# A change to a kernel

A Trainium2 kernel in Tile. Each change is traced through the code before it is run; then its result is given, and at the end why.

## The inputs

From the reference program:

~~~python
D_MODEL = 2048
BATCH = 1
SEQ = 256
DEPTH = 1
HEAD_DIM = 128
N_HEADS_A = 8
N_HEADS_B = 8
MIX_WIDTH = (N_HEADS_A + N_HEADS_B) * HEAD_DIM
KV_RANK = 256
IDX_HEADS = 16
IDX_DIM = 64
TOPK_MAX = 256
N_BUCKETS = 32
MAX_DISTANCE = 128
D_FF = 5632
CONV_WIDTH = 3
Q_BLOCK = 128
EPS = 1e-6
COL_SIZES = (
    N_HEADS_A * HEAD_DIM,
    KV_RANK,
    IDX_HEADS * IDX_DIM,
    IDX_DIM,
    IDX_HEADS,
    N_HEADS_B * HEAD_DIM,
    N_HEADS_B * HEAD_DIM,
    N_HEADS_B * HEAD_DIM,
    N_HEADS_B,
)
D_IN = sum(COL_SIZES)
kernel_name = 'hymba_dsa_fox_convffn_layer'
_drawn_inputs = setup_inputs
def setup_inputs(seed: int = 0) -> dict:
    key = jax.random.key(seed)
    ks = jax.random.split(key, 15)
    f32 = jnp.float32
    n = lambda k, s: jax.random.normal(k, s, f32)
    return {
        'x': n(ks[0], (BATCH, SEQ, D_MODEL)),
        'w_in': n(ks[1], (DEPTH, D_MODEL, D_IN)) * D_MODEL ** -0.5,
        'kv_norm_g': 1.0 + 0.02 * n(ks[2], (DEPTH, KV_RANK)),
        'w_uk': n(ks[3], (DEPTH, N_HEADS_A, HEAD_DIM, KV_RANK)) * KV_RANK ** -0.5,
        'w_uv': n(ks[4], (DEPTH, N_HEADS_A, KV_RANK, HEAD_DIM)) * KV_RANK ** -0.5,
        't5_table': 0.5 * n(ks[5], (N_BUCKETS, N_HEADS_A)),
        'fgate_b': 3.0 + 0.1 * n(ks[6], (DEPTH, N_HEADS_B)),
        'w_o': n(ks[7], (DEPTH, MIX_WIDTH, D_MODEL)) * MIX_WIDTH ** -0.5,
        'norm1_g': 1.0 + 0.02 * n(ks[8], (DEPTH, D_MODEL)),
        'norm2_g': 1.0 + 0.02 * n(ks[9], (DEPTH, D_MODEL)),
        'w_up': n(ks[10], (DEPTH, D_MODEL, 2 * D_FF)) * D_MODEL ** -0.5,
        'conv_w': 0.5 * n(ks[11], (DEPTH, CONV_WIDTH, 2 * D_FF)),
        'conv_b': 0.02 * n(ks[12], (DEPTH, 2 * D_FF)),
        'w_down': n(ks[13], (DEPTH, D_FF, D_MODEL)) * D_FF ** -0.5,
        'final_g': 1.0 + 0.02 * n(ks[14], (D_MODEL,)),
    }
def setup_inputs(seed=0):
    import zlib
    import numpy as np
    out = dict(_drawn_inputs(seed))
    spreads = {}
    factors = {'kv_norm_g': 8.0, 'fgate_b': 35.696, 'norm2_g': 4.828, 'conv_b': 4.455, 'final_g': 7.749}
    for name, (base, spread) in spreads.items():
        noise = np.random.default_rng([zlib.crc32(name.encode()), seed]).standard_normal(out[name].shape)
        drawn = base * np.exp(spread * noise) if base else spread * noise
        out[name] = __import__('jax').numpy.asarray(drawn.astype(out[name].dtype))
    for name, factor in factors.items():
        out[name] = (out[name] * factor).astype(out[name].dtype)
    return out
~~~

## The kernel

This version passes the check below. Lines that stand in the diff are not repeated here, as marked.

~~~python
import math
from contextlib import ExitStack
import numpy as np
import concourse.bass as bass
import concourse.tile as tile
from concourse import mybir
from concourse._compat import with_exitstack
from concourse.masks import make_identity
F32 = mybir.dt.float32
F32R = mybir.dt.float32r
AF = mybir.ActivationFunctionType
ALU = mybir.AluOpType
T = 256
DM = 2048
KT = DM // 128
FF = 5632
FT = FF // 128
EPS = 1e-6
BIG = 1e30
HEADS = 8
# ... lines 21 to 26 stand in the diff
          out: bass.AP):
    nc = tc.nc
    pe, act, dve, pool = nc.tensor, nc.scalar, nc.vector, nc.gpsimd
    PSUM = bass.MemoryType.PSUM
    const = ctx.enter_context(tc.tile_pool(name="const", bufs=1))
    wpool = ctx.enter_context(tc.tile_pool(name="weights", bufs=3))
    tmp = ctx.enter_context(tc.tile_pool(name="tmp", bufs=2))
    psa = ctx.enter_context(tc.tile_pool(name="psa", bufs=3, space=PSUM))
    psb = ctx.enter_context(tc.tile_pool(name="psb", bufs=5, space=PSUM))
    dram = ctx.enter_context(tc.tile_pool(name="dram", bufs=1, space=bass.MemoryType.DRAM))
# ... lines 37 to 51 stand in the diff
            dve.tensor_sub(l, src, f32(h))
# ... lines 53 to 112 stand in the diff
        ps = psb.tile([128, 512], F32, name="att")
        for tt in range(2):
# ... lines 115 to 121 stand in the diff
        with ExitStack() as actx:
# ... lines 123 to 160 stand in the diff
            nc.scalar.dma_start(f32(kx)[64:128, :, 1], f32(kx)[0:64, :, 0])
# ... lines 162 to 215 stand in the diff
                    dv = d[:, :2 * nk].rearrange("p (a k) -> p a k", a=2)
                    ts = slice(tt * 128, tt * 128 + 128)
# ... lines 218 to 224 stand in the diff
                        w = tm[:, tt, 64 + 2 * i + a:65 + 2 * i + a]
                        r = rl[:, a * nk:a * nk + nk]
                        if i == 0 and a == 0:
# ... lines 228 to 256 stand in the diff
                for tt in range(2):
                    ts = slice(tt * 128, tt * 128 + 128)
                    o = lg[:, tt * T:tt * T + T]
                    pe.matmul(o, q[:, 0, ts], k[:, 0], start=True, stop=False)
                    pe.matmul(o, q[:, 0, ts], k[:, 1], start=False, stop=False)
                    pe.matmul(o, q[:, 1, ts], k[:, 0], start=False, stop=True)
                p = ap2.tile([128, 384], F32, name="p")
                st = ap2.tile([128, 8], F32, name="st")
                for i, (o, n, w) in enumerate(((256, 256, 0), (0, 128, 256))):
                    pv = p[:, w:w + n]
                    dve.tensor_tensor_reduce(out=pv, in0=lg[:, o:o + n], in1=comb[:, w:w + n], op0=ALU.add,
                                             op1=ALU.min, scale=-1.0, scalar=3e38, accum_out=st[:, i:i + 1])
                    act.activation(pv, pv, AF.Exp, bias=st[:, i:i + 1], scale=-1.0,
                                   accum_out=st[:, 2 + i:3 + i])
# ... lines 271 to 282 stand in the diff
                    for a, b in ((0, ph), (0, pl_), (1, ph)):
                        pe.matmul(o[:, :T], v[:, a, kt, col:col + 128], b[:, w:w + 256],
# ... lines 285 to 290 stand in the diff
                for half in range(2):
                    for q_, (wh, wl) in enumerate(load(win[nxt + half], 2048)):
                        for j in range(4):
                            k = half * 8 + q_ * 4 + j
                            c = slice(j * 256, j * 256 + 256)
                            for tt in range(2):
                                ts = slice(tt * 128, tt * 128 + 128)
                                a = accs[tt][:, 0]
# ... lines 299 to 317 stand in the diff
                    pe.matmul(nk[:, :T], sel, nhl[:, 1], start=False, stop=True)
                    cb = ap2.tile([128, 384], F32, name="comb")
                    for tt, w, n in ((1, 0, 256), (0, 256, 128)):
# ... lines 321 to 369 stand in the diff
            act.activation(ssq if first else q, x, AF.Square)
# ... lines 371 to 384 stand in the diff
            pool.memset(u[:, 0:2], 0.0)
        for i in range(FT):
# ... lines 387 to 397 stand in the diff
                for j in (1, 0):
                    dve.scalar_tensor_tensor(c, u[:, j:j + T], vt[:, CW + 3 * f + j:CW + 3 * f + j + 1], c,
                                             op0=ALU.mult, op1=ALU.add)
                cs.append(c)
# ... lines 402 to 417 stand in the diff
    nf = np.maximum(n, 1).astype(np.float32)
    large = ex + (np.log(nf / np.float32(ex)) / np.float32(math.log(MAXD / ex))
                  * np.float32(NB - ex)).astype(np.int32)
    return np.where(n < ex, n, np.minimum(large, NB - 1))
def _layout(i):
    f = lambda n: np.asarray(i[n])
    asc = np.ascontiguousarray
    def tiles(w, n):
        k, c = w.shape
        return asc(w.reshape(k // 128, 128, c // n, n).transpose(2, 1, 0, 3).reshape(c // n, 128, k // 128 * n))
    def cols(v):
        return v.reshape(-1, 128).T
    w = f("w_in")[0]
    cut = np.cumsum([1024, 256, 1024, 64, 16, 1024, 1024, 1024])
    aq, akv, aiq, aik, aiw, bq, bk, bv, bf = np.split(w, cut, axis=1)
    misc = np.zeros((DM, 128), np.float32)
# ... lines 434 to 440 stand in the diff
    win = asc(np.concatenate(parts))
    uk = f("w_uk")[0].reshape(4, 2, 128, 2, 128).transpose(0, 4, 3, 1, 2)
    uv = f("w_uv")[0].reshape(4, 2, 2, 128, 128).transpose(0, 3, 2, 1, 4)
    wkv = asc(np.stack([uk, uv], axis=2).reshape(4, 128, 1024))
    wo = f("w_o")[0]
    wo = tiles(np.concatenate([wo[1024:], wo[:1024]]), 128)
    def pairs(a):
        s = a.shape[:-1]
        return np.swapaxes(a.reshape(s + (2, FT, 128)), -3, -2).reshape(s + (2 * FF,))
    wup = tiles(pairs(f("w_up")[0]), 128)
    wdn = tiles(f("w_down")[0], 128)
    vec = np.zeros((128, NVEC), np.float32)
    vec[:, G1:G1 + 16], vec[:, G2:G2 + 16], vec[:, GF:GF + 16] = (
        cols(f("norm1_g")[0]), cols(f("norm2_g")[0]), cols(f("final_g")))
    vec[:, KVG:KVG + 2] = cols(f("kv_norm_g")[0])
    vec[96:104, FB] = f("fgate_b")[0]
    vec[:, CW:CW + 264] = pairs(f("conv_w")[0]).reshape(3, 88, 128).transpose(2, 1, 0).reshape(128, 264)
    vec[:, CB:CB + 88] = cols(pairs(f("conv_b")[0]))
    dist = np.maximum(255 - np.arange(384), 0)
    onehot = (np.arange(NB)[:, None] == _bucket(dist)[None]).astype(np.float32)
    xT = asc(f("x")[0].T.reshape(KT, 128, T).transpose(1, 0, 2))
    return {"xT": xT, "vec": vec, "onehot": onehot, "table": asc(f("t5_table")), "win": win, "wkv": wkv,
            "wo": wo, "wup": wup, "wdn": wdn}
def kernel(**inputs):
    import concourse.bacc as _bacc
    import concourse.tile as _tile
    from concourse.bass_utils import run_bass_kernel_spmd as _run
    arrays = _layout(inputs)
    nc = _bacc.Bacc("TRN2", target_bir_lowering=False, num_devices=1)
    args = [nc.dram_tensor(n, a.shape, mybir.dt.from_np(a.dtype), kind="ExternalInput").ap()
            for n, a in arrays.items()]
    args.append(nc.dram_tensor("out", (128, KT, T), F32, kind="ExternalOutput").ap())
    with _tile.TileContext(nc) as tc:
        layer(tc, *args)
    r = _run(nc, [arrays], core_ids=[0])
    got = r.results[0]["out"]
    return np.ascontiguousarray(got.transpose(2, 1, 0).reshape(1, T, DM))
~~~

## The check

Each version is built for the chip and then run in the instruction-level simulator with its race detector on. The run must end, and the outputs must be finite and agree with the reference within bounds. A version can fail by a data race, a semaphore race, a deadlock, NaN or inf, wrong values, a read of memory that it has not written, or a refusal by the build. The simulator fills memory that was never written with NaN and refuses most reads of bytes that still belong to an earlier tile. Tile gives a tile its slot at its first write; tiles of one tag take their slots in the order in which the code first writes them, while other ready work may be reordered; a deadlock over slots is found when the kernel is built. The race detector takes semaphore waits and drains, with what follows from them, as order. Queue order serves between TensorE's matmuls and transposes, except in the row-tile case below; on another engine it does not order a compute instruction's write after an earlier compute instruction's read, whatever the distance. It also counts as data races, when nothing orders them, two engines on one PSUM bank and 32-partition quadrant, reads included; two matmuls from different row tiles of one tiling mode into one bank and quadrant; and two Pool instructions in which different Q7 cores both read or both write the same 16 partitions, the cores being counted from each operand's start partition. A wait on an engine's compute instruction covers its earlier compute instructions. Most reads of SBUF or PSUM bytes last written under another tensor's name are refused, padding included.

## Change 1, to the kernel above

~~~diff
--- before.py
+++ after.py
@@ -21,6 +21,9 @@
 NB, MAXD = 32, 128
 G1, G2, GF, KVG, FB, CW, CB = 0, 16, 32, 48, 50, 51, 51 + 264
 NVEC = CB + 88
+NG = CW
+WB = 4
+L_QK, L_SM, L_TP = 2600, 3200, 1900
 @with_exitstack
 def layer(ctx: ExitStack, tc: tile.TileContext, xT: bass.AP, vec: bass.AP, onehot: bass.AP,
           table: bass.AP, win: bass.AP, wkv: bass.AP, wo: bass.AP, wup: bass.AP, wdn: bass.AP,
@@ -37,15 +40,12 @@
     def f32(ap):
         return ap.bitcast(F32)
     vt = const.tile([128, NVEC], F32, name="vt")
-    nc.scalar.dma_start(vt, vec)
+    nc.scalar.dma_start(vt[:, :NG], vec[:, :NG])
     x_sb = const.tile([128, KT, T], F32, name="x_sb")
-    for c in range(4):
-        nc.sync.dma_start(x_sb[:, 4 * c:4 * c + 4], xT[:, 4 * c:4 * c + 4])
     xg = const.tile([128, KT, 2, T], F32R, name="xg")
     ident = const.tile([128, 128], F32, name="ident")
-    make_identity(nc, ident)
     ones = const.tile([128, 2], F32, name="ones")
-    dve.memset(ones, 1.0)
+    mhalf = const.tile([128, 2], F32, name="mhalf")
     def split(h, l, src, scale=None):
         if scale is None:
             act.activation(h, src, AF.Copy)
@@ -53,60 +53,82 @@
         else:
             act.activation(h, src, AF.Copy, scale=scale)
             dve.scalar_tensor_tensor(l, src, scale, f32(h), op0=ALU.mult, op1=ALU.subtract)
+    clock = [0.0]
+    queue = []
+    def step(job):
+        try:
+            job[0] = clock[0] + next(job[1])
+        except StopIteration:
+            queue.remove(job)
+    def tick(ns):
+        clock[0] += ns
+        for job in list(queue):
+            if job in queue and job[0] <= clock[0]:
+                step(job)
+    def later(gen, lag):
+        job = [clock[0] + lag, gen]
+        queue.append(job)
+        return job
+    def finish(*jobs):
+        for job in jobs or list(queue):
+            while job in queue:
+                step(job)
+    def halves(raw, n):
+        for o in range(0, n, 1024):
+            m = min(1024, n - o)
+            wh = wpool.tile([128, 1024], F32R, name="wh", bufs=WB)
+            wl = wpool.tile([128, 1024], F32R, name="wl", bufs=WB)
+            split(wh[:, :m], wl[:, :m], raw[:, o:o + m])
+            yield wh, wl
     def load(src, n):
         raw = wpool.tile([128, 2048], F32, name="raw")
         nc.sync.dma_start(raw[:, :n], src)
-        parts = []
-        for o in range(0, n, 1024):
-            m = min(1024, n - o)
-            wh = wpool.tile([128, 1024], F32R, name="wh")
-            wl = wpool.tile([128, 1024], F32R, name="wl")
-            split(wh[:, :m], wl[:, :m], raw[:, o:o + m])
-            parts.append((wh, wl))
-        return parts
+        return list(halves(raw, n))
+    def mac(acc, wh, wl, r, first, last):
+        pe.matmul(acc, wh, r, start=first, stop=False, skip_group_check=True)
+        pe.matmul(acc[:, 0], wl, r[:, 0], start=False, stop=last, skip_group_check=True)
+    def evict(acc):
+        t = tmp.tile([128, T], F32, name="ev_t")
+        act.activation(t, acc[:, 1], AF.Copy)
+        return acc[:, 0], t
     def proj(srcs, rhs):
         acc = psa.tile([128, 2, T], F32, name="acc")
         n = sum(s.shape[-1] for s in srcs) // 128
         k = 0
         for s in srcs:
             for wh, wl in load(s, s.shape[-1]):
-                for j in range(8):
-                    if k == n:
-                        break
-                    r = rhs(k)
+                for j in range(min(8, n - k)):
                     c = slice(j * 128, j * 128 + 128)
-                    pe.matmul(acc, wh[:, c], r, start=(k == 0), stop=False, skip_group_check=True)
-                    pe.matmul(acc[:, 0], wl[:, c], r[:, 0], start=False, stop=(k == n - 1),
-                              skip_group_check=True)
+                    mac(acc, wh[:, c], wl[:, c], rhs(k), k == 0, k == n - 1)
                     k += 1
-        t = tmp.tile([128, T], F32, name="ev_t")
-        act.activation(t, acc[:, 1], AF.Copy)
-        return acc[:, 0], t
+                    tick(325)
+        return evict(acc)
     def xrhs(k):
         return xg[:, k]
-    def proj_in(i, scale=None):
-        a, t = proj([win[i]], xrhs)
+    def scaled(ev, scale=None):
+        a, t = ev
         u = tmp.tile([128, T], F32, name="ev_u", bufs=3)
         dve.tensor_add(u, a, t)
         if scale is not None:
             pool.tensor_mul(u, u, scale)
         return u
-    def token_scale(sqsum, width):
+    def proj_in(i, scale=None):
+        return scaled(proj([win[i]], xrhs), scale)
+    def token_scale(sqsums, width):
         ps = psb.tile([128, 512], F32, name="att")
         for tt in range(2):
-            pe.matmul(ps[:, tt:tt + 1], sqsum[:, tt * 128:tt * 128 + 128], ones[:, 0:1],
-                      start=True, stop=True)
+            for n, q in enumerate(sqsums):
+                pe.matmul(ps[:, tt:tt + 1], q[:, tt * 128:tt * 128 + 128], ones[:, 0:1],
+                          start=(n == 0), stop=(n == len(sqsums) - 1))
         v = tmp.tile([128, 2], F32, name="ts_v")
         dve.tensor_scalar(v, ps[:, 0:2], 1.0 / width, EPS, op0=ALU.mult, op1=ALU.add)
-        s = tmp.tile([128, 2], F32, name="ts_s")
-        act.activation(s, v, AF.Sqrt)
         r = tmp.tile([128, 2], F32, name="ts_r")
-        dve.reciprocal(r, s)
+        pool.tensor_tensor(r, v, mhalf, op=ALU.pow)
         e = tmp.tile([128, 2], F32, name="ts_e")
         dve.tensor_mul(e, r, r)
         dve.tensor_mul(e, e, v)
         dve.tensor_scalar(e, e, -0.5, 1.5, op0=ALU.mult, op1=ALU.add)
-        r2 = tmp.tile([128, 2], F32, name="ts_r2", bufs=2)
+        r2 = tmp.tile([128, 2], F32, name="ts_r2")
         dve.tensor_mul(r2, r, e)
         return r2
     def along_free(r):
@@ -115,7 +137,6 @@
             pe.matmul(ps[:, tt * 128:tt * 128 + 128], r[:, tt:tt + 1].to_broadcast([128, 128]), ident,
                       start=True, stop=True)
         return ps[:, :T]
-    mix = None
     with ExitStack() as mctx:
         mixp = mctx.enter_context(tc.tile_pool(name="mixp", bufs=1))
         mix = mixp.tile([128, 16, 2, T], F32R, name="mix")
@@ -123,38 +144,75 @@
             ap1 = actx.enter_context(tc.tile_pool(name="ap1", bufs=1))
             ap2 = actx.enter_context(tc.tile_pool(name="ap2", bufs=2))
             sq = ap1.tile([128, T], F32, name="sqsum")
+            rs1 = ap1.tile([128, 2], F32, name="rs1")
+            rb = ap1.tile([128, T], F32, name="rb")
+            rbq = ap1.tile([128, T], F32, name="rbq")
+            def squares(c):
+                s4 = ap1.tile([128, 4, T], F32, name="s4", tag="e0")
+                act.activation(s4, x_sb[:, 4 * c:4 * c + 4], AF.Square)
+                p4 = sq if c == 0 else tmp.tile([128, T], F32, name="p4")
+                dve.tensor_reduce(p4, s4.rearrange("p k t -> p t k"), axis=mybir.AxisListType.X, op=ALU.add)
+                if c:
+                    pool.tensor_add(sq, sq, p4)
+            def norm1():
+                yield 700
+                dve.tensor_copy(rs1, token_scale([sq], DM))
+                yield 1600
+                ps = along_free(rs1)
+                act.activation(rb, ps, AF.Copy)
+                act.activation(rbq, ps, AF.Copy, scale=128.0 ** -0.5)
+            accs = [psa.tile([128, 2, T], F32, name="acc") for _ in range(3)]
+            accs.append(psb.tile([128, 2, T], F32, name="att"))
+            evs = []
             for c in range(4):
-                for k in range(4 * c, 4 * c + 4):
-                    split(xg[:, k, 0], xg[:, k, 1], x_sb[:, k], vt[:, G1 + k:G1 + k + 1])
-                s4 = ap2.tile([128, 4, T], F32, name="s4", tag="early", bufs=1)
-                act.activation(s4, x_sb[:, 4 * c:4 * c + 4], AF.Square)
+                raw = wpool.tile([128, 2048], F32, name="raw")
                 if c == 0:
-                    dve.tensor_reduce(sq, s4.rearrange("p k t -> p t k"), axis=mybir.AxisListType.X, op=ALU.add)
+                    for n in range(2):
+                        nc.sync.dma_start(x_sb[:, 2 * n:2 * n + 2], xT[:, 2 * n:2 * n + 2])
+                        nc.sync.dma_start(raw[:, n * 1024:n * 1024 + 1024], win[0][:, n * 1024:n * 1024 + 1024])
+                    nc.sync.dma_start(vt[:, NG:], vec[:, NG:])
+                    make_identity(nc, ident)
+                    dve.memset(ones, 1.0)
+                    dve.memset(mhalf, -0.5)
                 else:
-                    p4 = tmp.tile([128, T], F32, name="p4")
-                    dve.tensor_reduce(p4, s4.rearrange("p k t -> p t k"), axis=mybir.AxisListType.X, op=ALU.add)
-                    pool.tensor_add(sq, sq, p4)
-            r1 = token_scale(sq, DM)
-            rs1 = ap1.tile([128, 2], F32, name="rs1")
-            dve.tensor_copy(rs1, r1)
-            rb_ps = along_free(rs1)
-            rb = ap1.tile([128, T], F32, name="rb")
-            act.activation(rb, rb_ps, AF.Copy)
-            rbq = ap1.tile([128, T], F32, name="rbq")
-            act.activation(rbq, rb_ps, AF.Copy, scale=128.0 ** -0.5)
+                    nc.sync.dma_start(x_sb[:, 4 * c:4 * c + 4], xT[:, 4 * c:4 * c + 4])
+                    nc.sync.dma_start(raw, win[c])
+                parts = []
+                for n, p in enumerate(halves(raw, 2048)):
+                    for k in (4 * c + 2 * n, 4 * c + 2 * n + 1):
+                        split(xg[:, k, 0], xg[:, k, 1], x_sb[:, k], vt[:, G1 + k:G1 + k + 1])
+                    parts.append(p)
+                order = [(j, f) for j in range(4) for f in range(4)]
+                if c == 3:
+                    order = [(j, f) for f in range(4) for j in range(4)]
+                    squares(3)
+                    later(norm1(), 1300)
+                for j, f in order:
+                    wh, wl = parts[j // 2]
+                    w = slice((j % 2 * 4 + f) * 128, (j % 2 * 4 + f) * 128 + 128)
+                    mac(accs[f], wh[:, w], wl[:, w], xg[:, 4 * c + j], c + j == 0, c + j == 6)
+                    tick(325)
+                    if c == 3 and j == 3:
+                        evs.append(evict(accs[f]))
+                if c < 3:
+                    squares(c)
+            finish()
             identr = ap1.tile([128, 128], F32R, name="identr")
             act.activation(identr, ident, AF.Copy)
-            oh = ap2.tile([NB, 384], F32, name="oh", tag="p")
-            nc.scalar.dma_start(oh, onehot)
-            tb = ap2.tile([NB, HEADS], F32, name="tb", tag="st")
-            nc.scalar.dma_start(tb, table)
-            ps = psb.tile([128, 512], F32, name="att")
-            pe.matmul(ps[:HEADS, :384], tb, oh, start=True, stop=True)
-            td = ap2.tile([HEADS, 384], F32, name="td", tag="p")
-            act.activation(td, ps[:HEADS, :384], AF.Copy)
             tdd = dram.tile([HEADS, 128, 384], F32, name="tdd")
-            nc.scalar.dma_start(tdd[0:HEADS], td[:, None, :].to_broadcast([HEADS, 128, 384]))
-            s = proj_in(0, rb)
+            def t5():
+                oh = ap2.tile([NB, 384], F32, name="oh", tag="p")
+                nc.scalar.dma_start(oh, onehot)
+                tb = ap2.tile([NB, HEADS], F32, name="tb", tag="st")
+                nc.scalar.dma_start(tb, table)
+                yield 20000
+                ps = psb.tile([128, 512], F32, name="att")
+                pe.matmul(ps[:HEADS, :384], tb, oh, start=True, stop=True)
+                td = ap2.tile([HEADS, 384], F32, name="td", tag="p")
+                act.activation(td, ps[:HEADS, :384], AF.Copy)
+                nc.scalar.dma_start(tdd[0:HEADS], td[:, None, :].to_broadcast([HEADS, 128, 384]))
+            later(t5(), 0)
+            s = scaled(evs[0], rb)
             kx = ap1.tile([128, 2, 2, T], F32R, name="kx")
             pool.memset(f32(kx), 0.0)
             split(kx[0:64, 0, 0], kx[0:64, 1, 0], s[0:64])
@@ -162,54 +220,58 @@
             sm = ap1.tile([128, T], F32, name="sm")
             dve.memset(sm, 0.0)
             dve.scalar_tensor_tensor(sm[64:80], s[64:80], 1.0 / 32.0, rb[64:80], op0=ALU.mult, op1=ALU.mult)
-            G = slice(96, 104)
-            gw = ap2.tile([128, 5, T], F32, name="gw", tag="early", bufs=1)
-            z, ab, y, y2, pl = (gw[G, n] for n in range(5))
-            e = ab
-            dve.tensor_scalar(z, s[G], vt[G, FB:FB + 1], None, op0=ALU.add)
-            dve.tensor_scalar(y, z, -1.0, None, op0=ALU.mult)
-            dve.tensor_tensor(ab, z, y, op=ALU.min)
-            act.activation(e, ab, AF.Exp)
-            dve.tensor_scalar(y2, e, 2.0, None, op0=ALU.add)
-            dve.reciprocal(y, y2)
-            dve.tensor_mul(y, y, e)
-            dve.tensor_mul(y2, y, y)
-            dve.tensor_scalar(pl, y2, 2.0 / 17, 2.0 / 15, op0=ALU.mult, op1=ALU.add)
-            for n in (13, 11, 9, 7, 5, 3, 1):
-                dve.tensor_mul(pl, pl, y2)
-                dve.tensor_scalar(pl, pl, 2.0 / n, None, op0=ALU.add)
-            dve.tensor_mul(pl, pl, y)
-            dve.tensor_scalar(z, z, -1.0, 0.0, op0=ALU.mult, op1=ALU.max)
-            dve.tensor_add(pl, pl, z)
-            dve.memset(ab, 1.0)
-            dve.tensor_tensor_scan(sm[G], ab, pl, 0.0, ALU.mult, ALU.add)
+            tm = ap1.tile([128, 2, 128], F32, name="tm")
             nhl = ap1.tile([128, 2, T], F32R, name="nhl")
-            split(nhl[:, 0], nhl[:, 1], sm)
-            ps = psb.tile([128, 512], F32, name="att")
-            for tt in range(2):
-                pe.transpose(ps[:, tt * 128:tt * 128 + 128], sm[:, tt * 128:tt * 128 + 128], ident)
-            tm = ap1.tile([128, 2, 128], F32, name="tm")
-            act.activation(tm, ps[:, :256], AF.Copy)
-            av = ap1.tile([128, 2, T], F32, name="av")
-            csq = ap1.tile([128, T], F32, name="csq")
-            for rt in range(2):
-                u = proj_in(1 + rt)
-                dve.tensor_mul(av[:, rt], u, rb)
-                q2 = tmp.tile([128, T], F32, name="p4")
-                act.activation(q2 if rt else csq, av[:, rt], AF.Square)
-                if rt:
-                    pool.tensor_add(csq, csq, q2)
-            rc = along_free(token_scale(csq, 256))
+            def gates():
+                G = slice(96, 104)
+                gw = ap1.tile([128, 5, T], F32, name="gw", tag="e0")
+                z, ab, y, y2, pl = (gw[G, n] for n in range(5))
+                e = ab
+                dve.tensor_scalar(z, s[G], vt[G, FB:FB + 1], None, op0=ALU.add)
+                dve.tensor_scalar(y, z, -1.0, None, op0=ALU.mult)
+                dve.tensor_tensor(ab, z, y, op=ALU.min)
+                act.activation(e, ab, AF.Exp)
+                dve.tensor_scalar(y2, e, 2.0, None, op0=ALU.add)
+                dve.reciprocal(y, y2)
+                dve.tensor_mul(y, y, e)
+                dve.tensor_mul(y2, y, y)
+                dve.tensor_scalar(pl, y2, 2.0 / 17, 2.0 / 15, op0=ALU.mult, op1=ALU.add)
+                for n in (13, 11, 9, 7, 5, 3, 1):
+                    dve.tensor_mul(pl, pl, y2)
+                    dve.tensor_scalar(pl, pl, 2.0 / n, None, op0=ALU.add)
+                dve.tensor_mul(pl, pl, y)
+                dve.tensor_scalar(z, z, -1.0, 0.0, op0=ALU.mult, op1=ALU.max)
+                dve.tensor_add(pl, pl, z)
+                dve.memset(ab, 1.0)
+                dve.tensor_tensor_scan(sm[G], ab, pl, 0.0, ALU.mult, ALU.add)
+                split(nhl[:, 0], nhl[:, 1], sm)
+                yield 12000
+                ps = psb.tile([128, 512], F32, name="att")
+                for tt in range(2):
+                    pe.transpose(ps[:, tt * 128:tt * 128 + 128], sm[:, tt * 128:tt * 128 + 128], ident)
+                act.activation(tm, ps[:, :256], AF.Copy)
+            later(gates(), 0)
+            av = ap1.tile([128, 4, T], F32, name="av", tag="e1")
+            csq = [av[:, 2 + rt] for rt in range(2)]
             cT = ap1.tile([128, 2, 2, T], F32R, name="cT")
             for rt in range(2):
-                dve.scalar_tensor_tensor(av[:, rt], av[:, rt], vt[:, KVG + rt:KVG + rt + 1], rc,
-                                         op0=ALU.mult, op1=ALU.mult)
-                split(cT[:, rt, 0], cT[:, rt, 1], av[:, rt])
+                dve.tensor_mul(av[:, rt], scaled(evs[1 + rt]), rb)
+                act.activation(csq[rt], av[:, rt], AF.Square)
+            def latent():
+                r = token_scale(csq, 256)
+                yield 1700
+                rc = along_free(r)
+                for rt in range(2):
+                    dve.scalar_tensor_tensor(av[:, rt], av[:, rt], vt[:, KVG + rt:KVG + rt + 1], rc,
+                                             op0=ALU.mult, op1=ALU.mult)
+                    split(cT[:, rt, 0], cT[:, rt, 1], av[:, rt])
+            later(latent(), 4000)
             sc = ap1.tile([128, 384], F32, name="sc")
-            for i in range(8):
-                u = proj_in(3 + i)
-                qi = ap2.tile([128, 2, T], F32R, name="qk", bufs=4)
-                split(qi[:, 0], qi[:, 1], u)
+            def causal(t, fill):
+                v = t[:, 128:384].rearrange("p (b j) -> p b j", b=2)
+                pool.affine_select(v, v, pattern=[[0, 2], [-1, 128]], compare_op=ALU.is_ge, fill=fill,
+                                   base=0, channel_multiplier=1)
+            def dots(i, qi):
                 for tt in (1, 0):
                     nk = 128 + 128 * tt
                     d = psb.tile([128, 512], F32, name="att")
@@ -218,7 +280,7 @@
                     pe.matmul(dv, qi[:, 0, ts], kx[:, 0, :, :nk], start=True, stop=False)
                     pe.matmul(dv, qi[:, 0, ts], kx[:, 1, :, :nk], start=False, stop=False)
                     pe.matmul(dv, qi[:, 1, ts], kx[:, 0, :, :nk], start=False, stop=True)
-                    rl = ap2.tile([128, 512], F32, name="rl")
+                    rl = ap2.tile([128, 512], F32, name="rl", tag="kk", bufs=4)
                     act.activation(rl[:, :2 * nk], d[:, :2 * nk], AF.Relu)
                     o = sc[:, 0:256] if tt else sc[:, 256:384]
                     for a in range(2):
@@ -228,29 +290,35 @@
                             dve.tensor_scalar(o, r, w, None, op0=ALU.mult)
                         else:
                             dve.scalar_tensor_tensor(o, r, w, o, op0=ALU.mult, op1=ALU.add)
-            def causal(t, fill):
-                v = t[:, 128:384].rearrange("p (b j) -> p b j", b=2)
-                pool.affine_select(v, v, pattern=[[0, 2], [-1, 128]], compare_op=ALU.is_ge, fill=fill,
-                                   base=0, channel_multiplier=1)
-            causal(sc, -3e38)
+                yield 0
+                if i == 7:
+                    causal(sc, -3e38)
+                    later(topk(), 1500)
             wk = ap1.tile([128, 384], F32, name="wk")
             m8 = ap1.tile([128, 16], F32, name="m8")
-            for r in range(8):
-                for tt in (1, 0):
-                    c = slice(0, 256) if tt else slice(256, 384)
-                    src = wk if r else sc
-                    dve.max(m8[:, tt * 8:tt * 8 + 8], src[:, c])
-                    dve.match_replace(wk[:, c], m8[:, tt * 8:tt * 8 + 8], src[:, c], -3e38)
             mb = ap1.tile([128, 384], F32, name="mb")
-            dve.tensor_tensor(mb, wk, sc, op=ALU.is_equal)
-            dve.tensor_scalar(mb, mb, -BIG, None, op0=ALU.mult)
+            def topk():
+                for r in range(8):
+                    for tt in (1, 0):
+                        c = slice(0, 256) if tt else slice(256, 384)
+                        src = wk if r else sc
+                        dve.max(m8[:, tt * 8:tt * 8 + 8], src[:, c])
+                        dve.match_replace(wk[:, c], m8[:, tt * 8:tt * 8 + 8], src[:, c], -3e38)
+                    yield 2500
+                dve.tensor_tensor(mb, wk, sc, op=ALU.is_equal)
+                dve.tensor_scalar(mb, mb, -BIG, None, op0=ALU.mult)
+            def query(i, u):
+                qi = ap2.tile([128, 2, T], F32R, name="qk", bufs=4)
+                split(qi[:, 0], qi[:, 1], u)
+                return qi
+            later(dots(0, query(0, scaled(evs[3]))), 16000)
+            for i in range(1, 8):
+                later(dots(i, query(i, proj_in(3 + i))), 2600)
             pts = []
             for n in range(2):
-                h = ap1.tile([128, 512], F32R, name=f"pth{n}")
-                l = ap1.tile([128, 512], F32R, name=f"ptl{n}")
-                pool.memset(f32(h)[:, :128], 0.0)
-                pool.memset(f32(l)[:, :128], 0.0)
-                pts.append((h, l))
+                hl = ap1.tile([128, 2, 512], F32R, name=f"pt{n}", tag=f"e{n}")
+                pool.memset(f32(hl)[:, :, :128], 0.0)
+                pts.append((hl[:, 0], hl[:, 1]))
             count = [0]
             def head(q, k, comb, v, col, slot):
                 lg = psb.tile([128, 512], F32, name="att")
@@ -271,12 +339,14 @@
                 dve.reciprocal(st[:, 4:6], st[:, 2:4])
                 dve.tensor_scalar(p[:, 0:256], p[:, 0:256], st[:, 4:5], None, op0=ALU.mult)
                 dve.tensor_scalar(p[:, 256:384], p[:, 256:384], st[:, 5:6], None, op0=ALU.mult)
+                yield L_SM
                 tp = psb.tile([128, 512], F32, name="att")
                 for dst, s_ in ((128, 128), (256, 256), (384, 0)):
                     pe.transpose(tp[:, dst:dst + 128], p[:, s_:s_ + 128], ident)
                 ph, pl_ = pts[count[0] % 2]
                 count[0] += 1
                 split(ph[:, 128:], pl_[:, 128:], tp[:, 128:])
+                yield L_TP
                 o = psb.tile([128, 512], F32, name="att")
                 n = 0
                 for kt, w in ((0, 256), (1, 0)):
@@ -285,6 +355,36 @@
                                   start=(n == 0), stop=(n == 5))
                         n += 1
                 split(mix[:, slot, 0], mix[:, slot, 1], o[:, :T])
+            kva = {}
+            def keys_values(pr):
+                (wh, wl), = load(wkv[pr], 1024)
+                wh, wl = (w.rearrange("p (a m c) -> p a m c", a=2, m=2) for w in (wh, wl))
+                yield 3000
+                ks = []
+                for hh in range(2):
+                    c = slice(hh * 128, hh * 128 + 128)
+                    o = psb.tile([128, 512], F32, name="att")
+                    n = 0
+                    for rt in range(2):
+                        for w, b in ((wh, 0), (wh, 1), (wl, 0)):
+                            pe.matmul(o[:, :T], w[:, 0, rt, c], cT[:, rt, b], start=(n == 0), stop=(n == 5))
+                            n += 1
+                    t = ap2.tile([128, 2, T], F32R, name="kk", tag="kk", bufs=4)
+                    split(t[:, 0], t[:, 1], o[:, :T])
+                    ks.append(t)
+                    yield 1000
+                o = psb.tile([128, 512], F32, name="att")
+                for tt in range(2):
+                    ts = slice(tt * 128, tt * 128 + 128)
+                    n = 0
+                    for rt in range(2):
+                        for w, b in ((wh, 0), (wh, 1), (wl, 0)):
+                            pe.matmul(o[:, tt * T:tt * T + T], cT[:, rt, b, ts], w[:, 1, rt, :],
+                                      start=(n == 0), stop=(n == 5))
+                            n += 1
+                v = ap2.tile([128, 2, 2, 256], F32R, name="v")
+                split(v[:, 0], v[:, 1], o.rearrange("p (a c) -> p a c", a=2))
+                kva[pr] = (ks, v)
             nxt = 11
             for pr in range(4):
                 accs = [psa.tile([128, 2, T], F32, name="acc") for _ in range(2)]
@@ -299,19 +399,13 @@
                                 pe.matmul(a, xg[:, k, 0, ts], wh[:, c], start=(k == 0), stop=False)
                                 pe.matmul(a, xg[:, k, 0, ts], wl[:, c], start=False, stop=False)
                                 pe.matmul(a, xg[:, k, 1, ts], wh[:, c], start=False, stop=(k == KT - 1))
+                            tick(650)
                 nxt += 2
                 v = ap2.tile([128, 2, 2, 256], F32R, name="v")
                 for tt in range(2):
                     split(v[:, 0, tt], v[:, 1, tt], accs[tt][:, 0], rs1[:, tt:tt + 1])
                 for hh in range(2):
                     h = 2 * pr + hh
-                    qk = []
-                    for scale in (rbq, rb):
-                        u = proj_in(nxt, scale)
-                        nxt += 1
-                        t = ap2.tile([128, 2, T], F32R, name="qk", bufs=4)
-                        split(t[:, 0], t[:, 1], u)
-                        qk.append(t)
                     nk = psb.tile([128, 512], F32, name="att")
                     sel = identr[:, 96 + h:97 + h].to_broadcast([128, 128])
                     pe.matmul(nk[:, :T], sel, nhl[:, 0], start=True, stop=False)
@@ -321,49 +415,50 @@
                         dve.tensor_scalar(cb[:, w:w + n], nk[:, :n], tm[:, tt, 96 + h:97 + h], None,
                                           op0=ALU.subtract)
                     causal(cb, -BIG)
-                    head(qk[0], qk[1], cb, v, hh * 128, h)
+                    qk = []
+                    for scale in (rbq, rb):
+                        qk.append(query(None, proj_in(nxt, scale)))
+                        nxt += 1
+                    later(head(qk[0], qk[1], cb, v, hh * 128, h), L_QK)
+                    if h == 7:
+                        later(keys_values(0), 0)
+            jobs = []
             for pr in range(4):
-                (wh, wl), = load(wkv[pr], 1024)
-                wh, wl = (w.rearrange("p (a m c) -> p a m c", a=2, m=2) for w in (wh, wl))
-                ks = []
-                for hh in range(2):
-                    c = slice(hh * 128, hh * 128 + 128)
-                    o = psb.tile([128, 512], F32, name="att")
-                    n = 0
-                    for rt in range(2):
-                        for w, b in ((wh, 0), (wh, 1), (wl, 0)):
-                            pe.matmul(o[:, :T], w[:, 0, rt, c], cT[:, rt, b], start=(n == 0), stop=(n == 5))
-                            n += 1
-                    t = ap2.tile([128, 2, T], F32R, name="kk", bufs=3)
-                    split(t[:, 0], t[:, 1], o[:, :T])
-                    ks.append(t)
-                o = psb.tile([128, 512], F32, name="att")
-                for tt in range(2):
-                    ts = slice(tt * 128, tt * 128 + 128)
-                    n = 0
-                    for rt in range(2):
-                        for w, b in ((wh, 0), (wh, 1), (wl, 0)):
-                            pe.matmul(o[:, tt * T:tt * T + T], cT[:, rt, b, ts], w[:, 1, rt, :],
-                                      start=(n == 0), stop=(n == 5))
-                            n += 1
-                v = ap2.tile([128, 2, 2, 256], F32R, name="v")
-                split(v[:, 0], v[:, 1], o.rearrange("p (a c) -> p a c", a=2))
+                finish(*[j for j in queue if j[1].gi_code is keys_values.__code__])
+                ks, v = kva[pr]
+                if pr < 3:
+                    later(keys_values(pr + 1), 3000)
                 for hh in range(2):
                     h = 2 * pr + hh
                     cb = ap2.tile([128, 384], F32, name="comb")
                     for w, n, j in ((0, 256, 0), (256, 128, 128)):
                         nc.scalar.dma_start(cb[:, w:w + n], bass.AP(
-                            tensor=tdd.tensor, offset=tdd.offset + h * 128 * 384 + 127 + j, ap=[[383, 128], [1, n]]))
+                            tensor=tdd.tensor, offset=tdd.offset + h * 128 * 384 + 127 + j,
+                            ap=[[383, 128], [1, n]]))
                     pool.tensor_add(cb, cb, mb)
-                    u = proj_in(nxt, rbq)
+                    q = query(None, proj_in(nxt, rbq))
                     nxt += 1
-                    t = ap2.tile([128, 2, T], F32R, name="qk", bufs=4)
-                    split(t[:, 0], t[:, 1], u)
-                    head(t, ks[hh], cb, v, hh * 128, 8 + h)
+                    jobs.append(later(head(q, ks[hh], cb, v, hh * 128, 8 + h), L_QK))
+            wo_accs = [psa.tile([128, 2, T], F32, name="acc") for _ in range(2)]
+            last = []
+            for o in range(2):
+                for n, (wh, wl) in enumerate(load(wo[o], 2048)):
+                    for j in range(8):
+                        k, c = 8 * n + j, slice(j * 128, j * 128 + 128)
+                        if k >= 13:
+                            finish(*[b for b in jobs[:k - 8]])
+                        if k < 15:
+                            mac(wo_accs[o], wh[:, c], wl[:, c], mix[:, k], k == 0, False)
+                            tick(325)
+                last.append((wh[:, 896:], wl[:, 896:]))
+            finish()
+            wo_evs = []
+            for o in range(2):
+                mac(wo_accs[o], *last[o], mix[:, 15], False, True)
+                wo_evs.append(evict(wo_accs[o]))
         ssq = const.tile([128, T], F32, name="ssq")
-        def residual(o, a, t, first):
-            u = tmp.tile([128, T], F32, name="ev_u", bufs=3)
-            dve.tensor_add(u, a, t)
+        def residual(o, ev, first):
+            u = scaled(ev)
             x = x_sb[:, o]
             dve.tensor_add(x, x, u)
             q = tmp.tile([128, T], F32, name="p4")
@@ -371,14 +466,17 @@
             if not first:
                 pool.tensor_add(ssq, ssq, q)
         for o in range(16):
-            a, t = proj([wo[o]], lambda k: mix[:, k])
-            residual(o, a, t, o == 0)
+            residual(o, wo_evs[o] if o < 2 else proj([wo[o]], lambda k: mix[:, k]), o == 0)
             split(xg[:, o, 0], xg[:, o, 1], x_sb[:, o], vt[:, G2 + o:G2 + o + 1])
     with ExitStack() as fctx:
         fp = fctx.enter_context(tc.tile_pool(name="fp", bufs=1))
         fw = fctx.enter_context(tc.tile_pool(name="fw", bufs=2))
         rb2 = fp.tile([128, T], F32, name="rb2")
-        act.activation(rb2, along_free(token_scale(ssq, DM)), AF.Copy)
+        def norm2():
+            r = token_scale([ssq], DM)
+            yield 1600
+            act.activation(rb2, along_free(r), AF.Copy)
+        job = later(norm2(), 2600)
         g = fp.tile([128, FT, 2, T], F32R, name="g")
         us = [fp.tile([128, T + 2], F32, name=f"us{n}") for n in range(4)]
         for u in us:
@@ -387,11 +485,10 @@
             cs = []
             for b in range(2):
                 f = 2 * i + b
-                a, t = proj([wup[f]], xrhs)
+                ev = proj([wup[f]], xrhs)
+                finish(job)
                 u = us[f % 4]
-                s = tmp.tile([128, T], F32, name="ev_u", bufs=3)
-                dve.tensor_add(s, a, t)
-                pool.tensor_mul(u[:, 2:], s, rb2)
+                pool.tensor_mul(u[:, 2:], scaled(ev), rb2)
                 c = fw.tile([128, T], F32, name=f"conv{b}")
                 act.activation(c, u[:, 2:], AF.Identity, scale=vt[:, CW + 3 * f + 2:CW + 3 * f + 3],
                                bias=vt[:, CB + f:CB + f + 1])
@@ -402,16 +499,29 @@
             act.activation(cs[0], cs[0], AF.Silu)
             pool.tensor_mul(cs[1], cs[0], cs[1])
             split(g[:, i, 0], g[:, i, 1], cs[1])
-        for o in range(16):
-            a, t = proj([wdn[o][:, 0:2048], wdn[o][:, 2048:4096], wdn[o][:, 4096:5632]], lambda k: g[:, k])
-            residual(o, a, t, o == 0)
-        rb3 = fp.tile([128, T], F32, name="rb3")
-        act.activation(rb3, along_free(token_scale(ssq, DM)), AF.Copy)
-        for o in range(16):
-            dve.scalar_tensor_tensor(x_sb[:, o], x_sb[:, o], vt[:, GF + o:GF + o + 1], rb3,
-                                     op0=ALU.mult, op1=ALU.mult)
-            if o % 4 == 3:
-                nc.sync.dma_start(out[:, o - 3:o + 1], x_sb[:, o - 3:o + 1])
+        for o in range(15):
+            residual(o, proj([wdn[o][:, c:min(c + 2048, FF)] for c in (0, 2048, 4096)], lambda k: g[:, k]), o == 0)
+            dve.tensor_scalar(x_sb[:, o], x_sb[:, o], vt[:, GF + o:GF + o + 1], None, op0=ALU.mult)
+        acc = psa.tile([128, 2, T], F32, name="acc")[:, 0]
+        k = 0
+        for c in (0, 2048, 4096):
+            n = min(2048, FF - c)
+            for wh, wl in load(wdn[15][:, c:c + n], n):
+                for j in range(min(8, FT - k)):
+                    w = slice(j * 128, j * 128 + 128)
+                    pe.matmul(acc, wh[:, w], g[:, k, 0], start=(k == 0), stop=False)
+                    pe.matmul(acc, wh[:, w], g[:, k, 1], start=False, stop=False)
+                    pe.matmul(acc, wl[:, w], g[:, k, 0], start=False, stop=(k == FT - 1))
+                    k += 1
+        x = x_sb[:, 15]
+        dve.tensor_add(x, acc, x)
+        q = tmp.tile([128, T], F32, name="p4")
+        act.activation(q, x, AF.Square)
+        rb3 = along_free(token_scale([ssq, q], DM))
+        dve.tensor_scalar(x, x, vt[:, GF + 15:GF + 16], None, op0=ALU.mult)
+        for a, b in ((0, 1), (1, 2), (2, 4), (4, 8), (8, 12), (12, 16)):
+            dve.tensor_tensor(x_sb[:, a:b], rb3[:, None, :].to_broadcast([128, b - a, T]), x_sb[:, a:b], op=ALU.mult)
+            nc.sync.dma_start(out[:, a:b], x_sb[:, a:b])
 def _bucket(n):
     n = np.asarray(n)
     ex = NB // 2
@@ -434,7 +544,10 @@
     misc[:, 0:64], misc[:, 64:80], misc[:, 96:104] = aik, aiw, bf
     bqt, bkt = tiles(bq, 128), tiles(bk, 128)
     bvt = tiles(bv, 256).reshape(4, 128, 2, 2048).transpose(0, 2, 1, 3)
-    parts = [tiles(misc, 128), tiles(akv, 128), tiles(aiq, 128)]
+    aiqt = tiles(aiq, 128)
+    first = np.concatenate([tiles(misc, 128), tiles(akv, 128), aiqt[:1]])
+    first = first.reshape(4, 128, 4, 4, 128).transpose(2, 1, 3, 0, 4).reshape(4, 128, 2048)
+    parts = [first, aiqt[1:]]
     for p in range(4):
         parts += [bvt[p], bqt[2 * p:2 * p + 1], bkt[2 * p:2 * p + 1], bqt[2 * p + 1:2 * p + 2], bkt[2 * p + 1:2 * p + 2]]
     parts.append(tiles(aq, 128))
~~~

### Trace

1. Hunks in order.
- Constants `NG = 51`, `WB = 4`, lags.
- `vt` load split at column 51; `x_sb` loads, `ident`, `ones` moved into the first loop; new `mhalf`.
- Trace-time job queue; `wh`/`wl` get 4 slots; `mac`, `evict`, `scaled`; `token_scale` accumulates a list and uses `ALU.pow` on `pool`.
- `mix = None` dropped.
- First projection into four accumulators (three `acc`, one `att`); `s4` on tag `e0`; `t5` deferred.
- `gates`, `latent`, `dots` deferred; `gw` on `e0`, `av` [128,4,T] on `e1`.
- `rl` joins tag `kk`, 4 slots.
- `topk` deferred; `pt0`/`pt1` on `e0`/`e1`.
- Yields in `head`; `keys_values` generator; `tick(650)`.
- `nk`/`cb` built before the projections; heads deferred; early `wo` accumulation.
- `norm2` deferred; new tail.
- `win[0:4]` re-laid.

2. First projection. `first` goes from (f, p, c, j, col) to (c, p, j, f, col). Half `j // 2` holds column `(j % 2 * 4 + f) * 128`, which matches `w`. Start is `c + j == 0`, and stop is `c + j == 6`, true only at c=3, j=3. In `mac` the first matmul covers the whole 2 KiB bank, so the 256-column add finds its bits set. `win` keeps 11 leading tiles: `3 + i` for i=1..7 gives 4..10, and `nxt = 11` agrees.

3. `ev_t` slots. `evict` allocates `ev_t` from `tmp` with 2 slots, and c=3 runs four evictions before any `scaled`.
- t0 and t1 take the slots. t2 needs the release of t0 by `dve.tensor_add(u, a, t)` in `scaled(evs[0], rb)`.
- That add needs only `accs[0]`, t0 and an `ev_u` slot. It is traced later, but other ready work may be reordered, so it can run first.
- t3 needs t1, released by `scaled(evs[1])`.
- `ev_u` has 3 slots, first written as s, u1, u2, u3. The add for u2 needs t2, which follows u0.
- u3 needs the release of one of u1, u2 and `s`; `s` is read by the `kx` split, `sm` and the first step of `gates`. These need `rb` and `gw`.
- `rb` comes from `norm1`, whose two `att` tiles take slots 2 and 3 of 5 beside `accs[3]`. `gw` needs the last `s4` released, which depends on `x_sb` only.
The chain has no back edge.

4. First reads of moved writes. `ident`, `ones` and `mhalf` are written at c=0. `norm1` is queued at c=3 after `squares(3)`, and `squares(0..2)` close their trips, so `sq` is complete. `tick` traces `rb` and `rbq` before use. `G1..FB` lie in columns 0..50, inside the early load; `CW` and `CB` arrive at c=0.

5. Deferred writers against the clock. One `proj` advances 16×325 = 5200. Time 0 is `later(t5(), 0)`, with nothing ticking until i=1.
- `gates` runs its first part at 325, writing `sm[G]` and `nhl`; its resume is due at 12325 and fires at the tick of 12350, writing `tm`.
- `latent` runs at 4225 and 6175, writing `cT`.
- `dots(1)` is queued at 5200 with lag 2600.

6. When does `dots(1)` fire relative to `tm`? Its due time is 7800, which is tick 24 exactly. Its body reads `w = tm[:, tt, 64 + 2 * i + a:65 + 2 * i + a]` and runs `dve.scalar_tensor_tensor(o, r, w, o, ...)` with `o` in `sc`. At 7800 `tm` has no traced write, since `act.activation(tm, ps[:, :256], AF.Copy)` comes at 12350. `sc` has none either: its initialising line is under `if i == 0 and a == 0`, and `dots(0)` is queued with lag 16000, firing at 16250.

7. Checking step 6 for a closing line. `later(dots(0, query(0, scaled(evs[3]))), 16000)` is evaluated at clock 0, so it is due at 16000. In `later(dots(i, query(i, proj_in(3 + i))), 2600)` the projection is evaluated first, so the clock reads 5200 for i=1. That count assumes 16 ticks of 325 per projection. `tick(325)` is indented inside the `j` loop with `k += 1`, `n` is 2048 // 128 = 16, so there are 16 ticks. The firing order is:
- `dots(1)` at 7800
- `tm` written at 12350
- `dots(2)`, queued 10400, at 13000
- `dots(0)` at 16250
- `dots(3)`, queued 15600, at 18200
`tick` steps every job whose time has come and keeps no order between jobs. `later` has no dependency argument, and no `finish` stands in that loop.

8. Is the clock at the `dots(0)` call the same as at loop entry? Between `later(t5(), 0)` and the loop over i there is no `proj` or `tick`; `scaled(evs[n])` uses stored evictions. The relative times stand, independent of the absolute offset of 64×325 from the first projection.

9. Consequence. Dependencies follow trace order, so the reads of `tm` and `sc` in `dots(1)` wait on no writer, and the later `tm` write is ordered after that read. `tm` has its own tag in `ap1` and nothing initialises it. For `sc`, the first access is an instruction that reads and writes it. Lines 218 to 224 are covered by the diff, and they contain the Relu and the choice of `o`, with no write of `sc`. `rl` itself is sound: `kx` and `qi` are written before it. So the first DVE instruction of `dots(1)` reads unwritten bytes through two operands. Later, `dots(0)` would overwrite `sc`, discarding index heads 2 to 5, which alters the top-64 selection.

10. Remaining places, briefly.
- `pts` on `e0`/`e1`: memsets are traced at 36400, after the last `gw` and `av` readers; both tags size to 5120 and 4096 bytes.
- `tdd` is written near 20500, and `mb` about 8×2600 after `dots(7)`; both precede the A heads.
- B heads: PV lands about 8000 after queueing, under the 10400 spacing, so two `pts` suffice.
- `finish(*jobs[:k - 8])` at k=13 completes slots 8..12, but `mix[:, 13]` is job index 5, outside `jobs[:5]`. By the clock, job 5 was queued two projections (10400) before the loop end and has finished; job 6 was queued 5200 before, and k=14 arrives 4550 later, total 9750, above about 8100. Slot 15 waits for `finish()`. Closed by timing.
- `pool.tensor_tensor(..., op=ALU.pow)` has SBUF operands only; whether GPSIMD accepts `pow`, the Trainium skill does not say.
- Tail: `rb3` is the single PSUM input; `GF` and `rb3` scalings commute, and squares precede the `GF` multiply.
- The SBUF total cannot be formed exactly; one extra `wh` and `wl` slot adds 8 KiB against shared tags.

11. Weighing. The read of `tm` and `sc` in `dots(1)` before any traced write follows from the lags alone and holds on every schedule. It should be met before the overwrite by `dots(0)` can show as wrong values. A build refusal over a tile read before its slot exists, over `pow`, or over space is possible but not shown by the printed lines, and NaN from the fill is the other form it could take. The forecast is a read of unwritten memory.

Verdict before the run: it reads memory that it has not written, or goes out of bounds (chance of passing: 5 in 100).

### Result

The version was refused by the build.

~~~text
ValueError: Not enough space for pool "fw" with 4 kb per partition, max_allocated=0 in MemoryType.SB. There was 0.3125 kb per partition left
  Pool allocated at kernel.py:473
  line 587, in kernel: layer(tc, *args)
~~~

## Trying a fix

Pool `fw` needs 4 KiB (`conv0`, `conv1`, two slots of 1 KiB each) but finds 0.3125 KiB, so 3.6875 KiB are missing. `const`, `weights` and `tmp` stay open through the FFN, and `g` alone takes 88 KiB. `WB = 4` gives `wh` and `wl` one more 4 KiB slot each; the removed `rb3` returned only 1 KiB. The repair must free 3.6875 KiB. One `wl` slot suffices and keeps `wh` at four: at most three pairs are still needed at once, as with `last` plus the halves of `wo[1]`. Steps 6 and 7 found a second fault behind this one: `dots(1)` is traced before `tm` and `sc` are written. Its lag, and that of `dots(2)`, must bring them behind `dots(0)`.

~~~diff
--- before.py
+++ after.py
@@ -78,5 +78,5 @@
             m = min(1024, n - o)
             wh = wpool.tile([128, 1024], F32R, name="wh", bufs=WB)
-            wl = wpool.tile([128, 1024], F32R, name="wl", bufs=WB)
+            wl = wpool.tile([128, 1024], F32R, name="wl", bufs=WB - 1)
             split(wh[:, :m], wl[:, :m], raw[:, o:o + m])
             yield wh, wl
@@ -314,5 +314,5 @@
             later(dots(0, query(0, scaled(evs[3]))), 16000)
             for i in range(1, 8):
-                later(dots(i, query(i, proj_in(3 + i))), 2600)
+                later(dots(i, query(i, proj_in(3 + i))), max(2600, 16000 - 5200 * i))
             pts = []
             for n in range(2):
~~~

The weights pool shrinks by 4 KiB, so `fw` should fit with 0.3125 KiB left. The jobs `dots(0)`, `dots(1)` and `dots(2)` all fall due at 16000 and fire at 16250 in queue order, after `tm` at 12350; `dots(3)` follows at 18200. At 15600 four `qk` tiles live in four slots, which is just enough. Remaining risks are `ALU.pow` on Pool, the four `ev_t` writes over two slots, and another hidden fault. A pass is somewhat likelier than not. Chance of passing: 64 in 100.

The patched version passed the check.

The pass confirms that the space fault is cured, for the check; the patched version was not run on a chip. The fourth `wl` slot is given up, and with it the fourth `wh`/`wl` pair in flight. One `raw` slot less would also fit. No run tested the lag hunk alone.

## Why change 1 failed

The rule is the SBUF budget: about 208 KiB usable per partition, by the Trainium skill, "SBUF — State Buffer". The pools open together must fit in it. The change adds 8192 B for the two slots and 32 B for `mhalf`, and removes 1024 B for `rb3` and 64 B for `ts_s`: a net growth of 7136 B. Before it, with three slots each for `wh` and `wl`, `fw` found these 7136 B and the 320 B of the message free, and left 3360 B spare.

On a chip. The build refuses this version, so no program exists and nothing reaches a chip.

The trace in hindsight. Step 10 went wrong: "The SBUF total cannot be formed exactly; one extra `wh` and `wl` slot adds 8 KiB against shared tags." The shared tags `e0`, `e1` and `kk` live in `ap1` and `ap2`, which close before `fp` and `fw` open, whereas `wpool` lives for the whole kernel. No step added up SBUF for the FFN phase. Every shape that it needs is printed. Even unpadded, the sum is 216252 B against about 208 KiB, so step 11's "not shown by the printed lines" is false as regards space.

The clock counts of steps 5 to 9 recount correctly, and the fault that they name is real by the code. No run showed it: the build stopped the failing version first, and the patched version had both hunks.

To carry over. When a change adds slots or tiles to a pool, above all to one that stays open over several phases, add up SBUF for each phase over the pools open together. Credit savings only from pools open in that phase, and rank a build refusal ahead of any run-time fault.
